# A change to a kernel

A Trainium2 kernel in raw Bass. Each change is traced through the code before it is run; then its result is given, and at the end why.

## The inputs

From the reference program:

~~~python
D_MODEL = 2048
BATCH = 1
SEQ = 512
DEPTH = 1
DEC_BATCH = 8
DEC_SEQ = 8
PAST_LEN = 4096
PAGE_SIZE = 128
CONV_DIM = D_MODEL
CONV_WIDTH = 3
GLA_HEADS = 4
GLA_DK_TOT = D_MODEL // 2
GLA_DV_TOT = D_MODEL
GLA_DK = GLA_DK_TOT // GLA_HEADS
GLA_DV = GLA_DV_TOT // GLA_HEADS
GLA_RANK = 16
GLA_TAU = 16.0
GLA_CHUNK = 64
NORM_EPS = 1e-6
SPLITS = (D_MODEL, D_MODEL, CONV_DIM, CONV_DIM, CONV_DIM, CONV_DIM,
          GLA_DK_TOT, GLA_DK_TOT, GLA_DV_TOT, GLA_DV_TOT, GLA_RANK)
IN_WIDTH = 2 * D_MODEL + 4 * CONV_DIM + 2 * GLA_DK_TOT + 2 * GLA_DV_TOT + GLA_RANK
kernel_name = "hybrid_shortconv_gla_step"
_drawn_inputs = setup_inputs
def setup_inputs(seed: int = 0) -> dict:
    key = jax.random.key(seed)
    ks = jax.random.split(key, 16)
    f32 = jnp.float32
    x_prompt = jax.random.normal(ks[0], (BATCH, SEQ, D_MODEL), f32)
    x_sample = jax.random.normal(ks[1], (DEC_BATCH, DEC_SEQ, D_MODEL), f32)
    state_conv = jax.random.normal(ks[2], (DEPTH, DEC_BATCH, CONV_WIDTH - 1, CONV_DIM), f32)
    state_gla = 0.5 * jax.random.normal(ks[3], (DEPTH, DEC_BATCH, GLA_HEADS, GLA_DK, GLA_DV), f32)
    norm_g = 1.0 + 0.02 * jax.random.normal(ks[4], (DEPTH, D_MODEL), f32)
    w_in = jax.random.normal(ks[5], (DEPTH, D_MODEL, IN_WIDTH), f32) * D_MODEL ** -0.5
    conv_w = jax.random.normal(ks[6], (DEPTH, CONV_WIDTH, CONV_DIM), f32) * CONV_WIDTH ** -0.5
    w_alpha2 = jax.random.normal(ks[7], (DEPTH, GLA_RANK, GLA_DK_TOT), f32) * GLA_RANK ** -0.5
    b_alpha = 0.01 * jax.random.normal(ks[8], (DEPTH, GLA_DK_TOT), f32)
    gla_norm_g = 1.0 + 0.02 * jax.random.normal(ks[9], (DEPTH, GLA_DV), f32)
    w_branch_a = jax.random.normal(ks[10], (DEPTH, CONV_DIM, D_MODEL), f32) * CONV_DIM ** -0.5
    w_branch_b = jax.random.normal(ks[11], (DEPTH, GLA_DV_TOT, D_MODEL), f32) * GLA_DV_TOT ** -0.5
    w_out = jax.random.normal(ks[12], (DEPTH, D_MODEL, D_MODEL), f32) * D_MODEL ** -0.5
    final_norm_g = 1.0 + 0.02 * jax.random.normal(ks[13], (D_MODEL,), f32)
    return {"x_prompt": x_prompt, "x_sample": x_sample, "state_conv": state_conv,
            "state_gla": state_gla, "norm_g": norm_g, "w_in": w_in, "conv_w": conv_w,
            "w_alpha2": w_alpha2, "b_alpha": b_alpha, "gla_norm_g": gla_norm_g,
            "w_branch_a": w_branch_a, "w_branch_b": w_branch_b, "w_out": w_out,
            "final_norm_g": final_norm_g}
def setup_inputs(seed=0):
    import zlib
    import numpy as np
    out = dict(_drawn_inputs(seed))
    spreads = {}
    factors = {'b_alpha': 8.0, 'gla_norm_g': 8.0, 'final_norm_g': 2.773}
    for name, (base, spread) in spreads.items():
        noise = np.random.default_rng([zlib.crc32(name.encode()), seed]).standard_normal(out[name].shape)
        drawn = base * np.exp(spread * noise) if base else spread * noise
        out[name] = __import__('jax').numpy.asarray(drawn.astype(out[name].dtype))
    for name, factor in factors.items():
        out[name] = (out[name] * factor).astype(out[name].dtype)
    return out
~~~

## The kernel

This version passes the check below. Parts that the changes do not touch are left out, as marked.

~~~python
from contextlib import ExitStack
import concourse.bass as bass
from concourse import mybir
ALU = mybir.AluOpType
ACT = mybir.ActivationFunctionType
AX_X = mybir.AxisListType.X
F32 = mybir.dt.float32
F32R = mybir.dt.float32r
U8 = mybir.dt.uint8
P = 128
EPS = 1e-6
TAU = 16.0
# ... lines 13 to 45 left out
NPAIR = PAIR_C + PAIRS_O
# ... lines 47 to 57 left out
def hybrid_kernel(nc, x_prompt, x_sample, state_conv, state_gla, norm_g, w_in, conv_w, w_alpha2,
# ... lines 59 to 61 left out
    D = x_prompt.shape[2]
    TP = x_prompt.shape[1]
    NS, LS = x_sample.shape[0], x_sample.shape[1]
    TS = NS * LS
    T = TP + TS
    H, DK, DV = state_gla.shape[2:]
    RANK = w_alpha2.shape[1]
    KT = D // P
    NT = TP // P
    KK, VV = DK // P, DV // P
    CH = KT // H
    UNIT = KT * P
# ... lines 74 to 79 left out
    S0 = P - TS
    NB = NT + NS
    assert (KT, NT, KK, VV, CH, TS, RANK) == (16, 4, 2, 4, 4, 64, 16)
# ... lines 83 to 97 left out
    o_d = nc.dram_tensor("o_d", [KT, P, T], F32, kind="Internal").ap()
    c_d = nc.dram_tensor("c_d", [P, KT * 2 * NS + 64], F32, kind="Internal").ap()
    gate_d = nc.dram_tensor("gate_d", [2, KT, P, T], F32, kind="Internal").ap()
    ma_d = nc.dram_tensor("ma_d", [KT, P, T], F32, kind="Internal").ap()
# ... lines 102 to 105 left out
    with ctx:
# ... lines 107 to 109 left out
        ctx.enter_context(nc.sbuf_tensor("arena", [P, arena_bytes // 4], F32))
# ... lines 111 to 120 left out
        raw = [put(f"raw{n}", [P, UNIT], F32) for n in range(2)]
        w_hi = [put(f"w_hi{n}", [P, UNIT], F32R) for n in range(2)]
        w_lo = [put(f"w_lo{n}", [P, UNIT], F32R) for n in range(2)]
# ... lines 124 to 139 left out
        conv_state = nc.alloc_sbuf_tensor_at("conv_state", [P, KT, 2 * NS], F32, offset=gate_at)
        mix_at = cursor["at"]
        mix_tile = put("mix_tile", [P, 2, T], F32)
        u_row = nc.alloc_sbuf_tensor_at("u_row", [P, 2, TP + 2], F32, offset=mix_at)
# ... lines 144 to 149 left out
        pair = put("pair", [P, TS], F32)
# ... lines 151 to 155 left out
        act_y = put("act_y", [P, KT, 2, T], F32R)
        y_end = cursor["at"]
        y_f32 = nc.alloc_sbuf_tensor_at("y_f32", [P, KT, 2, T], F32, offset=y_at)
# ... lines 159 to 187 left out
        lr_t = put("lr_t", [P, T], F32)
# ... lines 189 to 195 left out
        q_pad = put("q_pad", [P, 2, KK, 2, TS // 2], F32)
# ... lines 197 to 201 left out
        sq_s = nc.alloc_sbuf_tensor_at("sq_s", [P, VV * TS], F32, offset=kd_one_at)
        assert VV * TS <= DK
# ... lines 204 to 224 left out
        sum_4, state_c = spare(3)[:, 0, :], spare(3)[:, 1, 0:KT * 2 * NS]
        tail_c, vec_c = spare(5)[:, 0, 0:KT * (2 * NS + 2)], spare(5)[:, 1, 0:64]
        tail_rows = [spare(6 + b // 2)[0:2 * NS + 2, b % 2, 0:2 * P] for b in range(4)]
        acc = [ctx.enter_context(nc.psum_tensor(f"acc{n}", [P, 1024], F32)) for n in range(2)]
        bank = ctx.enter_context(nc.psum_tensor("bank", [P, 4, 512], F32))
        A0 = 512 - HALF
        half_bank = [acc[1][:, n * 512:(n + 1) * 512] for n in range(2)]
        b_gram, b_chunk = acc[0][:, 0:512], [acc[0][:, 0:512], acc[0][:, 512:1024]]
        b_keys = b_chunk[1]
        b_out, b_smp = bank[:, 2, :], bank[:, 3, :]
        cbal, cconv, cgla = 0, 8, 8 + 3 * KT
        NVEC = cgla + VV
        G4 = 4
        NXT = (NT + 1) * (KT // G4)
        S = {}
# ... lines 240 to 247 left out
        hi_ready, lo_ready, code_done = sem("hi_ready"), sem("lo_ready"), sem("code_done")
# ... lines 249 to 252 left out
        xt_done, h_hi, h_lo = sem("xt_done"), sem("h_hi"), sem("h_lo")
        lr_saved, lr_split, w2_split, c_out = sem("lr_saved"), sem("lr_split"), sem("w2_split"), sem("c_out")
# ... lines 255 to 297 left out
        START = 1
# ... lines 299 to 319 left out
        def load_unit(sp, u, src, par):
            if u >= 2:
                wait_turn(sp, lo_ready, u - 1 + START)
            k, c = src.shape[1], src.shape[2]
            sp.dma_start(raw[par][:, :].rearrange("p (k c) -> p k c", k=k), src).then_inc(raw_in[par], 16)
        def round_hi(act, u, par, turns):
            act.wait_ge(raw_in[par], 16 * turns)
            if u == 2:
                act.wait_ge(code_done, 1)
            elif u > 2:
                act.wait_ge(half_done, 2 * (u - 2))
# ... lines 331 to 336 stand in the diff
        def y_of(k, b, j):
            return act_y[:, k, b, j * HALF:(j + 1) * HALF]
        def slot_of(slot, b, f32=False):
            if isinstance(slot, int):
                return (x_f32 if f32 else act_x)[:, slot, 1 - b, :, :]
# ... lines 342 to 349 left out
        def psum_of(u):
            if u % 2 == 0:
                return [bank[:, n, 0:HALF] for n in range(3)]
            return [bank[:, 3, 0:HALF], acc[0][:, 0:HALF], acc[0][:, 512:512 + HALF]]
# ... lines 354 to 415 left out
        def _(sp):
# ... lines 417 to 419 left out
            for t in range(1, NT):
                sp.dma_start(x_rows[:, t, :], x_prompt[0, t * P:(t + 1) * P, :]).then_inc(x_in[t], 16)
                if t == 2:
                    sp.wait_ge(zeroed, 1)
                    sp.dma_start(raw[0][:, :].rearrange("p (k c) -> p k c", k=KT)[:, :, 0:RANK],
                                 w_in_k[:, :, c_lr:c_lr + RANK]).then_inc(raw_in[0], 16)
            sp.dma_start(x_rows[0:TS, NT, :], xs_rows).then_inc(x_in[NT], 16)
# ... lines 427 to 468 left out
            for u in range(NPAIR):
# ... lines 470 to 472 left out
                if u == 0:
                    sp.wait_ge(lo_ready, U_O - 1 + START)
# ... lines 475 to 479 left out
                if u == 1:
                    sp.wait_ge(lo_ready, U_O + START)
# ... lines 482 to 495 left out
                if u == 0:
                    sp.wait_ge(lo_ready, U_O + START)
# ... lines 498 to 507 left out
        def _(pool):
            nc.gpsimd.memset(raw[0][:, :], 0.0).then_inc(zeroed, 1)
            pool.dma_start(vec_rows[cbal:cbal + 8, :], b_alpha[0].rearrange("(k p) -> k p", p=P)).then_inc(const_in, 16)
            pool.dma_start(vec_rows[cconv:cconv + 3 * KT, :],
# ... lines 512 to 514 left out
            pool.dma_start(conv_rows[:, :], state_conv[0].rearrange("s r d -> (s r) d")).then_inc(const_in, 16)
            for g in range(2):
                w = TS // 2
                for r in range(0, P, w):
                    pool.dma_start(seq_sel[r:r + w, g * (NS // 2):(g + 1) * (NS // 2)],
                                   const_f32[S0 + g * w:S0 + (g + 1) * w,
# ... lines 521 to 526 stand in the diff
                    pool.dma_start(w2_rows[r0:r0 + RANK, :], w_alpha2[0, :, i * DK:(i + 1) * DK]).then_inc(w2_in, 16)
            nc.gpsimd.memset(w2_rows[:, :], 0.0).then_inc(zeroed, 1)
            pool.wait_ge(zeroed, 2)
            pool.dma_start(reset[:, :], const_f32[:, P:P + T]).then_inc(reset_in, 16)
            load_w2(0)
            pool.wait_ge(cst_ready, 1)
            pool.dma_start(c_d[:, 0:KT * 2 * NS], conv_state[:, :, :].rearrange("p k r -> p (k r)")).then_inc(c_out, 16)
            pool.dma_start(c_d[:, KT * 2 * NS:], cvec[:, :]).then_inc(c_out, 16)
# ... lines 535 to 544 left out
            for h in range(NH):
# ... lines 546 to 567 left out
                if i is not None:
                    w = P if c < NT else TS
# ... lines 570 to 623 left out
            pool.dma_start(state_c, c_d[:, 0:KT * 2 * NS]).then_inc(c_in, 16)
            pool.dma_start(vec_c, c_d[:, KT * 2 * NS:]).then_inc(c_in, 16)
# ... lines 626 to 702 left out
            def load_rows(m):
                cols = slice(m * 2 * P, (m + 1) * 2 * P)
                at = rows_of(m, range(NT + 1))
                for dst, src in ((at[:, 0:NT, :], x_prompt[0].rearrange("(t p) c -> p t c", p=P)[:, :, cols]),
                                 (at[0:S0, NT, :], x_prompt[0, LAST:TP, cols]), (at[S0:P, NT, :], xs_rows[:, cols]),
# ... lines 708 to 730 left out
        MID = TP // 2
# ... lines 732 to 734 left out
        def half_parts(j):
            left = HALF - MID
            if j == 0:
                return (slice(0, MID), slice(0, MID)), (slice(MID, HALF), slice(TP - 1, TP - 1 - left, -1))
            return (slice(0, TP - HALF), slice(TP - 1 - left, MID - 1, -1)), (slice(TP - HALF, HALF), slice(TP, T))
        def queries(tokens, l, turned=False):
            if l == len(LEVELS):
                return tokens
            B = LEVELS[l]
            first = 0 if turned else B
            return tokens.rearrange("p (c n) -> p c n", n=2 * B)[:, :, first:first + B]
        def of_both(tile, l, keys, ref=False):
            B = LEVELS[l]
            at = (0 if keys else MID) + ((B - 1 if keys else B) if ref else 0)
            first = tile[:, at:at + 1]
            return bass.AP(tensor=first.tensor, offset=first.offset,
                           ap=[list(first.ap[0]), [2 * B, MID // (2 * B)],
                               [(MID + 1 if ref else MID + B) if keys else -(MID + 1) if ref else B - MID, 2],
                               [0 if ref else 1, B]])
        def blocks_of(tile, l, keys):
            B = LEVELS[l]
            return tile[:, 0 if keys else MID:MID if keys else TP].rearrange("p (c h n) -> p c h n", h=2, n=B)
        def row_blocks(g):
            W = TS // 2
            return [slice(r, r + W) for r in (S0 + g * W, g * W, P - (g + 1) * W, (1 - g) * W)]
        def prompt_blocks(t, n):
            return t[:, :, 0:TP].rearrange("p k (c n) -> p k c n", n=n)
# ... lines 762 to 769 stand in the diff
            def row_squares(t):
                n = P if t < NT else TS
                act.wait_ge(x_in[t], 16)
                if t:
                    act.wait_ge(sq_done, t)
                A(w_lo[1][0:n, :], x_rows[0:n, t, :], ACT.Square,
                  accum_out=stat[0:n, t:t + 1]).then_inc(sq_done, 1)
            def row_roots(first, last):
                act.wait_ge(sq_done, last + 1)
                A(stat[:, 16 + first:17 + last], stat[:, first:last + 1], ACT.Sqrt, bias=eps[:, :], scale=1.0 / D
# ... lines 780 to 786 left out
            act.wait_ge(eps_set, 1)
            A(stat[:, 40:41], eps[:, :], ACT.Sqrt)
            row_root(0)
            row_root(1)
            for t in range(NT + 1):
                if t == 1:
# ... lines 793 to 809 stand in the diff
                if p in (0, 3, 6):
                    act.wait_ge(piece_in[src][u % 2], 16 * (u // PER_BUF[src] + 1))
                else:
                    act.wait_ge(w_sum, sums_before(g))
                if g >= RING:
                    act.wait_ge(prod_done, g - RING + 1)
                A(ring_hi[g % RING][:, :], piece_of[src][u % 2][:, :], ACT.Copy).then_inc(part_hi, 1)
            def save_half(v):
# ... lines 818 to 828 left out
                elif n < 4:
                    if i and n + j == 0:
                        act.wait_ge(gram_done, NLEVEL * i)
                    for of, to in half_parts(j):
                        if n < 2:
                            ins = A(qk[:, 1, n, to], src[:, of], ACT.Copy)
                        else:
                            ins = A(qk[:, 0, n - 2, to], src[:, of], ACT.Copy, scale=DK ** -0.5)
                    ins.then_inc(half_saved, 1)
                else:
# ... lines 839 to 843 left out
                    for of, to in half_parts(j):
                        ins = A(mix_tile[:, m % 2, to], src[:, of], ACT.Copy)
                    ins.then_inc(half_saved, 1)
            def chunk_outputs(i, c):
# ... lines 848 to 858 left out
                A(o_c[:, c % 2, :, :], ap, ACT.Copy).then_inc(chunk_sq, 1)
            def root(h, i, c):
                w = P if c < NT else TS
# ... lines 862 to 865 left out
            def save_kd(i, n):
# ... lines 867 to 869 left out
                A(kd_rows[:, 2 * n:2 * n + 2, :], b_out, ACT.Copy).then_inc(kd_saved, 1)
            def save_keys(i):
# ... lines 872 to 874 left out
                A(kd_seq[:, :, :], b_keys.rearrange("p (g d) -> p g d", g=2), ACT.Copy).then_inc(key_hi, 1)
            def save_v(i, m):
# ... lines 877 to 879 left out
                two = bank[:, 0:2, :].rearrange("p b c -> p (b c)")
                A(v_rows[:, :, m * P:(m + 1) * P], two[:, 0:NCH * P].rearrange("p (t c) -> p t c", c=P), ACT.Copy
                  ).then_inc(v_saved, 1)
            def seq_values(i):
# ... lines 884 to 886 left out
                for g in range(2):
                    own, under, _, _ = row_blocks(g)
                    A(v2[own, g, :], v_rows[own, NT, :], ACT.Copy)
                    ins = A(v2[under, g, :], v_rows[own, NT, :], ACT.Copy)
                ins.then_inc(v2_hi, 1)
            def mask_keys(i, j):
# ... lines 893 to 897 left out
                A(kd_one[:, :], kd_seq[:, j // (NS // 2), :].bitcast(F32), ACT.Copy, scale=seq_sel[:, j:j + 1]
                  ).then_inc(kd_hi, 1)
            def level_exp(i, l):
                act.wait_ge(lvl_diff, i * len(LEVELS) + l + 1)
                B = LEVELS[l]
# ... lines 903 to 909 left out
            def abs_logits(i):
                act.wait_ge(logits, i + 1)
                for kk in range(KK):
                    b = cvec[:, i * KK + cbal + kk:i * KK + cbal + kk + 1]
                    A(dec[:, kk, 0:TP], (b_smp, b_out)[kk], ACT.Abs, bias=b)
                    ins = A(dec[:, kk, TP:T], b_gram[:, kk * TS:(kk + 1) * TS], ACT.Abs, bias=b)
# ... lines 916 to 930 left out
            for h in range(NH):
# ... lines 932 to 943 left out
                if i is not None:
                    act.wait_ge(seq_mm, i * NS + NS)
                    A(q_state[:, :], b_smp, ACT.Copy).then_inc(inter_saved, 1)
# ... lines 947 to 978 left out
                if h - NH in (-6, -5, -2, -1):
                    q = {-6: 0, -5: 1, -2: 2, -1: 3}[h - NH]
                    act.wait_ge(x_raw, q + 1)
                    A(act_x[:, q, 1, :, :], x_f32[:, q, 0, :, :], ACT.Copy).then_inc(x_hi, 1)
# ... lines 983 to 985 left out
            def save(u, b, dst, p):
                act.wait_ge(prod_done, NPROD * u + p + 1)
                A(dst[:, :], psum_of(u)[b], ACT.Copy).then_inc(part_saved, 1)
# ... lines 989 to 1005 left out
            def save_tails(r):
# ... lines 1007 to 1009 left out
                for b in range(4):
                    ins = A(tail_rows[b], acc[1][0:2 * NS + 2, b * 2 * P:(b + 1) * 2 * P], ACT.Copy)
                ins.then_inc(tail_saved, 1)
            def slice_hi(u, p):
                m = u - PAIR_B
                act.wait_ge(c_made, 2 * m + (1 if p == 4 else 2))
                A(high_at(p), made_at(m, p), ACT.Copy).then_inc(t_hi, 1)
            def rest_hi(n):
# ... lines 1018 to 1030 left out
                A(slot_of(SLOTS[3][p], 0)[:, k0:k1, :], src, ACT.Copy).then_inc(x_hi, 1)
# ... lines 1032 to 1040 left out
            def save_c21(u):
                act.wait_ge(prod_done, NPROD * u + NPROD)
                act.wait_ge(c11_read, u + 1)
                A(mix[u % 2][:, 1, 0:HALF], psum_of(u)[1], ACT.Copy, scale=-1.0).then_inc(c21_act, 1)
            for u in range(NPAIR):
                kind = kind_of(u)
                last = kind_of(u - 1) if u else "branch"
                for p in range(NPROD):
# ... lines 1049 to 1067 left out
                    if p == 0 and last == "c":
                        act.wait_ge(prod_done, NPROD * u)
                        A(c_tile[1][:, 0, :], psum_of(u - 1)[1], ACT.Copy).then_inc(c21_act, 1)
# ... lines 1071 to 1088 left out
                    for h, start in ((1, PAIR_A), (2, PAIR_B)):
                        q = SPLITS[h - 1].get(g - (start - 1) * NPROD)
                        if q is not None:
# ... lines 1092 to 1096 left out
                            A(slot_of(slot, 0), slot_of(slot, 1, True), ACT.Copy).then_inc(x_hi, 1)
                    m = u - PAIR_B
                    if 0 <= m < MADE and p == 5:
                        act.wait_ge(c11_read, u + 1)
                        A(slot_of(SLOTS[3][0], 0)[:, m, :], made_at(m, 0), ACT.Copy).then_inc(x_hi, 1)
# ... lines 1102 to 1117 left out
            def scale_row(t, count):
# ... lines 1119 to 1122 left out
                for _, part in parts_of_row(t):
                    ins = A(part, part, ACT.Copy, scale=stat[:, 24 + t:25 + t])
# ... lines 1125 to 1133 left out
            squares(L, LATE, 1, 2, L + 1, L + 2)
            scale_row(SCALED_BY_ACT[0], 1)
            root_out(LATE, 2)
            scale_row(SCALED_BY_ACT[1], 2)
        @block.tensor
# ... lines 1139 to 1146 stand in the diff
                return mm
            def stay_warm(n):
                for _ in range(n):
                    nc.tensor.transpose(bank[:, 0, 0:P], ident[:, :], ident[:, :])
            def turn_constants():
                pe.wait_ge(const_in, 16 * 13)
                nc.tensor.transpose(bank[:, 1, 256:256 + NVEC], vec_rows[0:NVEC, :], ident[0:NVEC, 0:NVEC])
                for k in range(KT):
                    tr = nc.tensor.transpose(bank[:, 1, k * 2 * NS:(k + 1) * 2 * NS], conv_rows[:, k * P:(k + 1) * P],
                                             ident[0:2 * NS, 0:2 * NS])
                tr.then_inc(cst_t, 1)
            pe.wait_ge(g_in, 16)
            pe.wait_ge(mean_set, 1)
            for b in range(4):
# ... lines 1161 to 1188 stand in the diff
                if i:
                    pe.wait_ge(lvl_merged, NLEVEL * i)
                    pe.wait_ge(kd_saved, 2 * i)
                    if i > 1:
                        pe.wait_ge(inter_saved, i - 1)
                        pe.wait_ge(ssq_ready, NCH * (i - 1))
                for kk in range(KK):
                    w = w2_r[:, kk * P:(kk + 1) * P]
                    nc.tensor.matmul((b_smp, b_out)[kk], w, lr_r[0:LR_END, 0:TP], start=True, stop=True)
                    mm = nc.tensor.matmul(b_gram[:, kk * TS:(kk + 1) * TS], w, lr_r[0:LR_END, TP:T],
                                          start=True, stop=True)
                mm.then_inc(logits, 1)
            def turn_kd(i, n):
# ... lines 1202 to 1208 left out
                for c in range(2):
                    t0 = (n * 2 + c) * P
                    for kk in range(KK):
                        o = (c * KK + kk) * P
                        tr = nc.tensor.transpose(b_out[:, o:o + P], mix_tile[:, kk, t0:t0 + P], ident[:, :])
                        if n == 0:
                            tr = nc.tensor.transpose(b_keys[:, o:o + P], dec[:, kk, c * P:(c + 1) * P], ident[:, :])
                tr.then_inc(kd_turned, 1)
            def turn_v(i, m):
# ... lines 1218 to 1222 left out
                two = bank[:, 0:2, :].rearrange("p b c -> p (b c)")
                for c in range(NCH):
                    t0 = c * P if c < NT else LAST
                    tr = nc.tensor.transpose(two[:, c * P:(c + 1) * P], mix_tile[:, m % 2, t0:t0 + P], ident[:, :])
                tr.then_inc(v_turned, 1)
            def level(i, l):
# ... lines 1229 to 1244 left out
                if l < len(LEVELS) and 2 * LEVELS[l] <= LS:
                    for kk in range(KK):
                        mm = nc.tensor.matmul(b_gram[:, G_S:G_S + TS // 2], dec[:, kk, LAST:T],
                                              queries(dec[:, kk, TP:T], l),
                                              start=(kk == 0), stop=(kk == KK - 1))
                if l == len(LEVELS) - 1:
                    for kk in range(KK):
                        mm = nc.tensor.matmul(b_gram[:, G_S + TS:G_S + 2 * TS], qk[:, 1, kk, LAST:T],
                                              qk[:, 0, kk, TP:T], start=(kk == 0), stop=(kk == KK - 1))
                mm.then_inc(gram_done, 1)
            def pair_queries(i, a):
# ... lines 1256 to 1262 left out
                for b in range(2):
                    for kk in range(KK):
                        r = (b * KK + kk) * (TS // 2)
                        nc.tensor.matmul(b_smp[r:r + TS // 2, :], q_pad[:, a % 2, kk, b, :], state_of(2 * a + b)[:, kk, :],
                                         start=(a == 0), stop=(a == NS // 2 - 1))
            def sample(i, j):
# ... lines 1269 to 1274 left out
                for kk in range(KK):
                    mm = nc.tensor.matmul(bank[:, kk, :], kd_one[:, kk * P:(kk + 1) * P],
# ... lines 1277 to 1303 left out
            def sample_outputs(i, v):
# ... lines 1305 to 1309 left out
                out = b_out[:, v * TS:(v + 1) * TS]
                nc.tensor.matmul(out, q_state[:, v * P:(v + 1) * P], pair[:, :], start=True, stop=False)
                mm = nc.tensor.matmul(out, v_rows[S0:P, NT, v * P:(v + 1) * P], scores[S0:P, TP:T],
# ... lines 1313 to 1315 left out
            def mean(h, i, c):
                w = P if c < NT else TS
                pe.wait_ge(ssq_ready, i * NCH + c + 1)
                pe.wait_ge(half_saved, h + 1)
                nc.tensor.matmul(half_bank[h % 2][:, HALF:HALF + w], mean_w[:, :], ssq[:, 0:w], start=True, stop=True
                                 ).then_inc(mean_mm, 1)
            for h in range(NH):
                u, j = U_BODY + h // 2, h % 2
                par = u % 2
# ... lines 1325 to 1331 stand in the diff
                if j == 0:
                    pe.wait_ge(lo_ready, u + 1 + START)
                i = head_at(h - 1, AT_CHUNK[NT])
# ... lines 1335 to 1340 stand in the diff
                mm.then_inc(half_done, 1)
                i = head_at(h, AT_LOGITS)
                if i is not None:
                    logits_of(i)
                if h == AT_MASKS:
                    pe.wait_ge(neg_part, 1)
                    pe.wait_ge(abs_done, 1)
                    for l in range(len(LEVELS)):
                        tr = nc.tensor.transpose(acc[0][:, l * P:(l + 1) * P], mask_stage[:, l * P:(l + 1) * P],
                                                 ident[:, :])
                    tr.then_inc(cst_t, 1)
# ... lines 1352 to 1373 left out
            def turn_tails(r):
# ... lines 1375 to 1379 left out
                for q in range(KH):
                    t = r * 4 + q % 4 + q // 4 * KH
                    tr = nc.tensor.transpose(acc[1][0:2 * NS + 2, q * P:(q + 1) * P],
                                             tail_c[:, t * (2 * NS + 2):(t + 1) * (2 * NS + 2)], ident[:, :])
                tr.then_inc(tail_turned, 1)
# ... lines 1385 to 1387 left out
            def turn_out(u, n):
# ... lines 1389 to 1397 left out
                for c in range(NT + 1):
                    tr = turned(u, n, c, acc[1][:, c * P:(c + 1) * P])
                tr.then_inc(out_turned, 1)
            def turn_early():
# ... lines 1402 to 1404 left out
                for n in range(2):
                    for c in EARLY:
                        o = (2 * EARLY.index(c) + n) * P
                        tr = turned(NPAIR - 1, n, c, acc[1][:, o:o + P])
                tr.then_inc(out_turned, 1)
                for c in LATE:
                    tr = turned(NPAIR - 1, 0, c, acc[1][:, (4 + c) * P:(5 + c) * P])
                tr.then_inc(out_turned, 1)
            def turn_late():
                pe.wait_ge(c11_read, NPAIR - 1)
                pe.wait_ge(*c21_done(NPAIR - 1))
                for c in LATE:
                    tr = turned(NPAIR - 1, 1, c, bank[:, 0, c * P:(c + 1) * P])
                tr.then_inc(out_turned, 1)
# ... lines 1419 to 1474 left out
        def _(dve):
            V = nc.vector
            dve.sem_inc(lo_ready, START)
# ... lines 1478 to 1500 left out
            def spread_g(b):
                dve.wait_ge(g_spread, b + 1)
                V.tensor_scalar(g_rows[:, b * 512:(b + 1) * 512], bank[:, b, :], float(DV), None, ALU.mult
# ... lines 1504 to 1506 left out
            def scale_rows(t):
                n = P if t < NT else TS
# ... lines 1509 to 1520 left out
            for t in range(NT + 1):
                if t == 1:
                    dve.wait_ge(hi_ready, 1)
                    lr_w = w_hi[0][:, :].rearrange("p (k c) -> p k c", k=KT)
                    V.tensor_tensor(lr_w[:, :, LR_LO:LR_LO + RANK],
                                    raw[0][:, :].rearrange("p (k c) -> p k c", k=KT)[:, :, 0:RANK],
                                    lr_w[:, :, 0:RANK].bitcast(F32), ALU.subtract).then_inc(lo_ready, 1)
                if t < NT:
                    scale_rows(t + 1)
                n = P if t < NT else TS
# ... lines 1531 to 1540 stand in the diff
            V.tensor_scalar(cvec[:, NVEC:NVEC + VV], cvec[:, cgla:cgla + VV], -1.0, None, ALU.mult)
# ... lines 1542 to 1548 stand in the diff
            low, high = (slice(r, r + RANK) for r in LR_ROWS[2:])
            link(V.tensor_copy(scores[code, :], lr_t[code, :]))
            link(V.tensor_copy(lr_r[0:LR_END, :], lr_t[0:LR_END, :]))
            V.tensor_copy(lr_r[high, :], lr_r[code, :].bitcast(F32))
            V.tensor_tensor(lr_r[low, :], scores[code, :], lr_r[code, :].bitcast(F32), ALU.subtract
                            ).then_inc(lr_split, 1)
            def split_w2(i):
# ... lines 1556 to 1559 left out
                V.tensor_tensor(w2_r[high, :], w2_rows[high, :], w2_r[high, :].bitcast(F32), ALU.subtract
                                ).then_inc(w2_split, 1)
            split_w2(0)
            def split_lo(g):
                u, p = g // NPROD, g % NPROD
                dve.wait_ge(part_hi, g + 1)
                V.tensor_tensor(ring_lo[g % RING][:, :], piece_of[SOURCE[p]][u % 2][:, :],
                                ring_hi[g % RING][:, :].bitcast(F32), ALU.subtract).then_inc(part_lo, 1)
            def add_pieces(g):
# ... lines 1569 to 1579 left out
                if p == 4:
                    ins = V.tensor_tensor(a21, a11, a22, ALU.subtract)
# ... lines 1582 to 1586 left out
            def h_diff(q, a, b, step):
                low, high = x_f32[:, q, 0, :, :], x_f32[:, q, 1, :, :]
                if step == 0:
                    link(V.tensor_tensor(low, h_of(*a, 1), h_of(*b, 1), ALU.subtract))
                if step == 1:
                    link(V.tensor_tensor(high, h_of(*a, 0), h_of(*b, 0), ALU.subtract))
# ... lines 1593 to 1595 left out
            def h_neg(q, t, b, step):
                low = x_f32[:, q, 0, :, :]
                if step == 0:
                    link(V.scalar_tensor_tensor(out=low, in0=x_f32[:, t, 0, :, :], scalar=-1.0, in1=h_of(*b, 0),
                                                op0=ALU.mult, op1=ALU.subtract))
                if step == 1:
                    link(V.tensor_tensor(low, low, h_of(*b, 1), ALU.subtract))
                    dve.sem_inc(x_raw, 1)
            def x_low(q):
                V.tensor_tensor(act_x[:, q, 0, :, :], x_f32[:, q, 0, :, :], act_x[:, q, 1, :, :].bitcast(F32),
                                ALU.subtract).then_inc(x_lo, 1)
            def level_diff(i, l):
                if l == 0:
                    dve.wait_ge(kd_turned, 2 * i + 1)
                B = LEVELS[l]
                if l:
                    dve.wait_ge(gram_done, i * NLEVEL + l)
                for kk in range(KK):
                    for keys in (True, False):
                        ins = V.tensor_tensor(blocks_of(dec[:, kk], l, keys), of_both(cum[:, kk], l, keys),
                                              of_both(cum[:, kk], l, keys, True), ALU.subtract)
                    if 2 * B <= LS:
                        c = sample_blocks(cum, 2 * B)[:, kk]
                        ref = c[:, :, B - 1:B].to_broadcast(list(c.shape))
                        ins = V.tensor_tensor(sample_blocks(dec, 2 * B)[:, kk], c, ref, ALU.subtract)
                ins.then_inc(lvl_diff, 1)
            def level_mult(i, l):
                B = LEVELS[l]
# ... lines 1624 to 1626 left out
                for kk in range(KK):
# ... lines 1628 to 1630 left out
                    if 2 * B <= LS:
                        for half in range(2):
                            a, b = (t[:, kk, TP:T].rearrange("p (c n) -> p c n", n=2 * B)[:, :, half * B:(half + 1) * B]
# ... lines 1634 to 1636 left out
            def level_merge(i, l):
                if l == 0:
                    if i:
                        dve.wait_ge(chunk_mm, (i - 1) * NCH + NT)
                    link(V.memset(scores[:, 0:TP], 0.0))
                if l == 3:
                    if i:
                        dve.wait_ge(chunk_mm, i * NCH)
                    link(V.memset(scores[:, TP:T], 0.0))
# ... lines 1646 to 1654 left out
                if l < len(LEVELS) and 2 * LEVELS[l] <= LS:
                    ins = V.copy_predicated(queries(scores[S0:P, TP:T], l), queries(masks[S0:P, l, S0:P], l),
                                            b_gram[S0:P, G_S:G_S + TS // 2].rearrange("p (c n) -> p c n", n=LEVELS[l]))
                if l == len(LEVELS) - 1:
                    link(ins)
                    ins = V.copy_predicated(scores[S0:P, TP:T], masks[S0:P, l + 1, S0:P],
                                            b_gram[S0:P, G_S + TS:G_S + 2 * TS])
                ins.then_inc(lvl_merged, 1)
            def sample_update(i, j):
                dve.wait_ge(seq_mm, i * NS + j + 1)
                for kk in range(KK):
                    st = state_of(j)[:, kk, :]
                    V.scalar_tensor_tensor(out=st, in0=st, scalar=decay_end[:, kk, NT + j:NT + j + 1],
                                           in1=bank[:, kk, :], op0=ALU.mult, op1=ALU.add).then_inc(seq_upd, 1)
            def pad_queries(i, a):
# ... lines 1670 to 1676 left out
                two = qe[:, :, TP + 2 * a * LS:TP + 2 * (a + 1) * LS].rearrange("p k (b c) -> p k b c", b=2)
                V.tensor_copy(q_pad[:, a % 2, :, :, a * LS:(a + 1) * LS], two).then_inc(q_set, 1)
            def key_parts(i):
                dve.wait_ge(key_hi, i + 1)
                V.tensor_tensor(kd_seq[0:S0, :, :], b_keys[0:S0, :].rearrange("p (g d) -> p g d", g=2),
                                kd_seq[0:S0, :, :].bitcast(F32), ALU.subtract).then_inc(seq_kd, 1)
            def seq_values(i):
                dve.wait_ge(v2_hi, i + 1)
                for g in range(2):
                    own, _, by_lo, by_lo2 = row_blocks(g)
                    for rows in (by_lo, by_lo2):
                        ins = V.tensor_tensor(v2[rows, g, :], v_rows[own, NT, :], v2[own, g, :].bitcast(F32),
                                              ALU.subtract)
# ... lines 1690 to 1703 left out
            def sum_squares(i, c):
# ... lines 1705 to 1710 left out
                else:
                    w = TS
# ... lines 1713 to 1715 left out
                    o_s = o_c[:, 0, :, 0:TS]
                    link(V.tensor_copy(o_s, b_out[:, 0:VV * TS].rearrange("p (v t) -> p v t", v=VV)))
                    link(V.tensor_tensor(sq, o_s, o_s, ALU.mult))
                V.tensor_reduce(ssq[:, 0:w], sq.rearrange("p v t -> p t v"), AX_X, ALU.add).then_inc(ssq_ready, 1)
            def normalise(h, i, c):
                w = P if c < NT else TS
# ... lines 1722 to 1727 left out
            def neg_logits(i):
                dve.wait_ge(abs_done, i + 1)
                for kk in range(KK):
                    b = cvec[:, i * KK + cbal + kk:i * KK + cbal + kk + 1]
                    V.tensor_scalar(cum[:, kk, 0:TP], (b_smp, b_out)[kk], b, 0.0, ALU.add, ALU.min)
                    ins = V.tensor_scalar(cum[:, kk, TP:T], b_gram[:, kk * TS:(kk + 1) * TS], b, 0.0, ALU.add, ALU.min)
                ins.then_inc(neg_part, 1)
            def log_decays(i):
                dve.wait_ge(neg_part, i + 1)
                dve.wait_ge(soft_part, i + 1)
                link(V.tensor_tensor(dec[:, :, :], cum[:, :, :], dec[:, :, :], ALU.subtract))
                if i == 0:
                    dve.wait_ge(reset_in, 16)
                for kk in range(KK):
                    for of, to in ((slice(0, MID), slice(0, MID)), (slice(MID, TP), slice(TP - 1, MID - 1, -1)),
                                   (slice(TP, T), slice(TP, T))):
                        ins = V.tensor_tensor_scan(cum[:, kk, to], reset[:, of], dec[:, kk, of], 0.0, ALU.mult, ALU.add)
                ins.then_inc(cum_ready, 1)
            def key_diff(i):
# ... lines 1747 to 1750 left out
                for t0, t1, w, last in ((0, MID, P, P - 1), (MID, TP, P, 0), (TP, T, LS, LS - 1)):
                    for kk in range(KK):
                        c, to = (t[:, kk, t0:t1].rearrange("p (c n) -> p c n", n=w) for t in (cum, mix_tile))
                        ins = V.tensor_tensor(to, c, c[:, :, last:last + 1].to_broadcast(list(c.shape)), ALU.subtract)
                ins.then_inc(kd_diff, 1)
            def decay_keys(i):
                dve.wait_ge(kd_exp, i + 1)
                dve.wait_ge(half_saved, NHALF * i + 4)
                for kk in range(KK):
                    both = [t.rearrange("p (g o t) -> p g o t", g=2, o=1).to_broadcast([P, 2, 4, TS // 2])
                            for t in (mix_tile[:, kk, TP:T], qk[:, 1, kk, TP:T])]
                    V.tensor_tensor(dec[:, kk, 0:2 * P].rearrange("p (g o t) -> p g o t", g=2, o=4), *both, ALU.mult)
                V.tensor_tensor(mix_tile[:, :, 0:TP], mix_tile[:, :, 0:TP], qk[:, 1, :, 0:TP], ALU.mult
                                ).then_inc(kd_ready, 1)
            def all_masks():
                dve.wait_ge(cst_t, 2)
                staged, n = mask_stage[:, :].rearrange("p (l t) -> p l t", t=P), len(LEVELS)
                link(V.tensor_tensor(masks[:, 0:n, :], staged[:, 0:n, :],
                                     acc[0][:, 0:n * P].rearrange("p (l t) -> p l t", t=P), ALU.add))
# ... lines 1770 to 2067 left out
            def first_slice_lo(m):
                dve.wait_ge(x_hi, 4 + 2 * NPROD + m + 1)
                slot = SLOTS[3][0]
                V.tensor_tensor(slot_of(slot, 1)[:, m, :], made_at(m, 0), slot_of(slot, 0)[:, m, :].bitcast(F32),
                                ALU.subtract).then_inc(x_lo, 1)
            def rest_lo(n):
# ... lines 2074 to 2079 left out
                V.tensor_tensor(slot_of(slot, 1)[:, k0:k1, :], src, slot_of(slot, 0)[:, k0:k1, :].bitcast(F32),
                                ALU.subtract).then_inc(x_lo, 1)
# ... lines 2082 to 2108 left out
            first = {"c": conv_c, "x": conv_x, "b": conv_b, "g": close_add, "o": close_add, "ga": gates, "gb": gates}
            dve.wait_ge(half_saved, NH)
            V.memset(u_row[:, :, 0:2], 0.0)
            for u in range(NPAIR):
                kind = kind_of(u)
                last = kind_of(u - 1) if u else "branch"
                for p in range(NPROD):
# ... lines 2116 to 2145 left out
                    for h, start in ((1, PAIR_A), (2, PAIR_B)):
                        q = SPLITS[h - 1].get(g - (start - 1) * NPROD)
                        if q is not None:
                            slot = SLOTS[h][0 if q in AHEAD[h - 1] else q]
                            dve.wait_ge(x_hi, split_count(h - 1, q))
                            V.tensor_tensor(slot_of(slot, 1), slot_of(slot, 1, True), slot_of(slot, 0).bitcast(F32),
                                            ALU.subtract).then_inc(x_lo, 1)
# ... lines 2153 to 2245 left out
~~~

## The check

Each version is built for the chip and then run in the instruction-level simulator with its race detector on. The run must end, and the outputs must be finite and agree with the reference within bounds. A version can fail by a data race, a semaphore race, a deadlock, NaN or inf, wrong values, a read of memory that it has not written, or a refusal by the build. The simulator fills memory that was never written with NaN and refuses most reads of bytes that still belong to an earlier tile.

## Change 1, to the kernel above

~~~diff
--- before.py
+++ after.py
@@ -331,6 +331,8 @@
             nc.scalar.activation(w_hi[par][:, :], raw[par][:, :], ACT.Copy).then_inc(hi_ready, 1)
         def subtract_lo(dve, u, par):
             dve.wait_ge(hi_ready, u + 1)
+            if u == 2:
+                dve.wait_ge(lo_ready, u + START)
             nc.vector.tensor_tensor(w_lo[par][:, :], raw[par][:, :], w_hi[par][:, :].bitcast(F32),
                                     ALU.subtract).then_inc(lo_ready, 1)
         PASSES = ((0, 0), (0, 1), (1, 0))
@@ -521,6 +523,10 @@
                                              P + T + g * (NS // 2):P + T + (g + 1) * (NS // 2)]).then_inc(const_in, 16)
             pool.dma_start(mask_stage, const_f32[:, P + T + NS:P + T + NS + NLEVEL * P]).then_inc(const_in, 16)
             pool.wait_ge(const_in, 16 * 13)
+            pool.wait_ge(hi_ready, 2)
+            pool.wait_ge(lo_ready, 1 + START)
+            nc.gpsimd.tensor_tensor(w_lo[1][:, :], raw[1][:, :], w_hi[1][:, :].bitcast(F32), ALU.subtract
+                                    ).then_inc(lo_ready, 1)
             pool.wait_ge(xt_done, NXT)
             def load_w2(i):
                 for r0 in LR_ROWS:
@@ -762,8 +768,15 @@
         def sample_blocks(t, n):
             return t[:, :, TP:T].rearrange("p k (c n) -> p k c n", n=n)
         def lr_parts(h):
-            prompt = bank[:, 2:4, :].rearrange("p b (q h t) -> p (b q) h t", q=2, h=2)
-            return prompt[:, :, h, :], bank[:, 0, h * TS:(h + 1) * TS]
+            first = bank[:, 2:4, :].rearrange("p b (q h t) -> p (b q) h t", q=2, h=2)
+            w = P + TS
+            return first[:, 0:NT - 1, h, :], bank[:, 0, h * w:(h + 1) * w]
+        def lr_halves():
+            return lr_t[:, 0:TP - P].rearrange("p (c t) -> p c t", c=NT - 1), lr_t[:, TP - P:T]
+        def turned_group(t, g, n):
+            if t == NT:
+                return acc[0][:, g * G4 * n:(g + 1) * G4 * n]
+            return acc[g // 2][:, g % 2 * 512:g % 2 * 512 + G4 * n]
         @block.scalar
         def _(act):
             A = nc.scalar.activation
@@ -793,17 +806,16 @@
                     round_hi(act, 0, 0, 1)
                 if t + 2 <= NT:
                     row_root(t + 2)
-                if t == NT:
+                if t == NT - 1:
                     round_hi(act, 1, 1, 1)
                 n = P if t < NT else TS
                 for g in range(KT // G4):
                     act.wait_ge(xt_done, t * (KT // G4) + g + 1)
                     A(act_y[:, g * G4:(g + 1) * G4, 0, t * P:t * P + n],
-                      acc[g // 2][:, g % 2 * 512:g % 2 * 512 + G4 * n].rearrange("p (k t) -> p k t", k=G4),
-                      ACT.Copy).then_inc(h_hi, 1)
+                      turned_group(t, g, n).rearrange("p (k t) -> p k t", k=G4), ACT.Copy).then_inc(h_hi, 1)
             act.wait_ge(code_done, 1)
-            A(lr_t[:, 0:TP].rearrange("p (c t) -> p c t", c=NT), lr_parts(0)[0], ACT.Copy)
-            A(lr_t[:, TP:T], lr_parts(0)[1], ACT.Copy).then_inc(lr_saved, 1)
+            A(lr_halves()[0], lr_parts(0)[0], ACT.Copy)
+            A(lr_halves()[1], lr_parts(0)[1], ACT.Copy).then_inc(lr_saved, 1)
             def split_hi(g):
                 u, p = g // NPROD, g % NPROD
                 src = SOURCE[p]
@@ -1139,8 +1151,8 @@
         def _(pe):
             pe.wait_ge(ident_in, 16)
             def forget_code(t):
-                n = P if t < NT else TS
-                out = bank[:, 2 + t // 2, t % 2 * 256:t % 2 * 256 + 2 * n] if t < NT else bank[:, 0, 0:2 * n]
+                n = P if t < NT - 1 else P + TS
+                out = bank[:, 2 + t // 2, t % 2 * 256:t % 2 * 256 + 2 * n] if t < NT - 1 else bank[:, 0, 0:2 * n]
                 for k in range(KT):
                     mm = nc.tensor.matmul(out, w_hi[0][:, k * P:(k + 1) * P],
                                           act_y[:, k, :, t * P:t * P + n], start=(k == 0), stop=(k == KT - 1))
@@ -1161,28 +1173,25 @@
                 nc.tensor.matmul(bank[:, b, :], mean_w[0:1, :], g_rows[0:1, b * 512:(b + 1) * 512], start=True, stop=True
                                  ).then_inc(g_spread, 1)
             pe.wait_ge(g_set, 4)
-            WARM = (10, 8, 8, 8, 0)
+            WARM = (10, 8, 8, 0, 0)
             for t in range(NT + 1):
                 n = P if t < NT else TS
                 stay_warm(WARM[t])
+                if t == NT - 1:
+                    turn_constants()
                 pe.wait_ge(x_scaled, t + 1)
                 for g in range(KT // G4):
                     if t:
-                        pe.wait_ge(h_lo, (t - 1) * (KT // G4) + g + 1)
+                        pe.wait_ge(h_lo, (t - 1) * (KT // G4) + (g if t < NT else g // 2) + 1)
                     for k in range(G4):
-                        o = g % 2 * 512 + k * n
-                        tr = nc.tensor.transpose(acc[g // 2][:, o:o + n],
+                        tr = nc.tensor.transpose(turned_group(t, g, n)[:, k * n:(k + 1) * n],
                                                  x_rows[0:n, t, (g * G4 + k) * P:(g * G4 + k + 1) * P],
                                                  ident[0:n, 0:n])
                     tr.then_inc(xt_done, 1)
                 if t == 1:
                     pe.wait_ge(lo_ready, 1 + START)
-                if t:
+                if 0 < t < NT:
                     forget_code(t - 1)
-                if t == NT - 1:
-                    turn_constants()
-            pe.wait_ge(h_lo, NXT)
-            forget_code(NT).then_inc(code_done, 1)
             def logits_of(i):
                 pe.wait_ge(w2_split, i + 1)
                 pe.wait_ge(lr_split, 1)
@@ -1325,7 +1334,7 @@
                 if h >= 2:
                     pe.wait_ge(half_saved, h - 1)
                 else:
-                    pe.wait_ge(h_lo, NXT)
+                    pe.wait_ge(h_lo, (NT - 1) * (KT // G4) + 3 if h == 0 else NXT)
                 i, c = bit_at(h - 2, AT_MEAN)
                 if i is not None:
                     pe.wait_ge(o_ready, i * NCH + c + 1)
@@ -1335,6 +1344,9 @@
                 for k in range(KT):
                     if i is not None and k % 2 and k < 2 * VV:
                         sample_outputs(i, k // 2)
+                    if h == 0 and k == 6:
+                        pe.wait_ge(h_lo, NXT)
+                        forget_code(NT - 1).then_inc(code_done, 1)
                     for n, (a, b) in enumerate(PASSES):
                         mm = nc.tensor.matmul(half_bank[h % 2][:, 0:HALF], (w_hi, w_lo)[a][par][:, k * P:(k + 1) * P],
                                               y_of(k, b, j), start=(k == 0 and n == 0), stop=(k == KT - 1 and n == 2))
@@ -1531,10 +1543,8 @@
                 for g in range(KT // G4):
                     dve.wait_ge(h_hi, t * (KT // G4) + g + 1)
                     hk = act_y[:, g * G4:(g + 1) * G4, :, t * P:t * P + n]
-                    V.tensor_tensor(hk[:, :, 1, :],
-                                    acc[g // 2][:, g % 2 * 512:g % 2 * 512 + G4 * n].rearrange("p (k t) -> p k t", k=G4),
+                    V.tensor_tensor(hk[:, :, 1, :], turned_group(t, g, n).rearrange("p (k t) -> p k t", k=G4),
                                     hk[:, :, 0, :].bitcast(F32), ALU.subtract).then_inc(h_lo, 1)
-            subtract_lo(dve, 1, 1)
             dve.wait_ge(const_in, 16 * 13)
             dve.wait_ge(cst_t, 1)
             link(V.tensor_copy(cvec[:, 0:NVEC], bank[:, 1, 256:256 + NVEC]))
@@ -1542,7 +1552,7 @@
             V.tensor_copy(conv_state[:, :, :].rearrange("p k r -> p (k r)"), bank[:, 1, 0:KT * 2 * NS]
                           ).then_inc(cst_ready, 1)
             dve.wait_ge(lr_saved, 1)
-            lr_p, lr_s = lr_t[:, 0:TP].rearrange("p (c t) -> p c t", c=NT), lr_t[:, TP:T]
+            lr_p, lr_s = lr_halves()
             V.tensor_tensor(lr_p, lr_p, lr_parts(1)[0], ALU.add)
             link(V.tensor_tensor(lr_s, lr_s, lr_parts(1)[1], ALU.add))
             code = slice(0, RANK)
~~~

### Trace

1. Hunks in order.
- H1, `subtract_lo`: for `u == 2` adds `dve.wait_ge(lo_ready, u + START)`.
- H2, GpSimd: takes over the subtract for unit 1 (`raw[1]`, `w_hi[1]`, `w_lo[1]`); waits on `hi_ready`, `lo_ready`, increments `lo_ready`.
- H3: `lr_parts` covers three tiles in banks 2-3 plus 192 columns per half in bank 0; new `lr_halves`, `turned_group` (tile 4 packed into `acc[0]`).
- H4, ScalarE: `round_hi(act, 1, 1, 1)` moves from t=4 to t=3; reads through the new helpers.
- H5, `forget_code`: t=3 covers 192 tokens, output `bank[:, 0, 0:384]`.
- H6, TensorE: `WARM[3]=0`, `turn_constants()` before tile 3, new `h_lo` waits, last `forget_code` removed.
- H7: head h=0 waits `h_lo` 15 in place of 20.
- H8: `forget_code(3)` and `code_done` move into h=0, k=6.
- H9, VectorE: `turned_group`; `subtract_lo(dve, 1, 1)` removed.
- H10: `lr_halves()` for the add.

2. `lo_ready` counts (H1, H2, H9). START gives 1, the VectorE subtract at t=1 gives 2, GpSimd gives 3 after its wait for `1 + START` = 2, unit 2 gives 4. Can different increments meet one value? GpSimd increments only after 2 is seen. VectorE's unit 2 increments only after `u + START` = 3 is seen. Each value has a single source: TensorE's `u + 1 + START` is 3 for u=1, `load_unit` for u=2 waits `u - 1 + START` = 2, for u=3 it waits 3. The removed block held one wait, `hi_ready` 2, which GpSimd repeats. H1 closes this suspicion.

3. The write to `w_lo[1]`. `row_squares` uses `w_lo[1][0:n, :]` as scratch on ScalarE. In the loop `row_root(t + 2)` for row 4 runs at t=2, and `row_roots` waits `sq_done` `last + 1` = 5. The body of `row_root` is left out. `round_hi(1)` at t=3 follows that wait, its `hi_ready` = 2 is what GpSimd waits for, so the squares precede the new write. `raw[1]` is covered by `act.wait_ge(raw_in[par], 16 * turns)` through the same chain. `w_hi[0]` gives count 1 at t=1, `w_hi[1]` count 2 at t=3, unchanged in order.

4. Legality on GpSimd. All three operands are SBUF, so the PSUM ban does not apply. The output is `F32R`. Is a float32r output legal on this engine? The Trainium skill does not say. Neighbours: `pool.wait_ge(xt_done, NXT)` follows, then `memset(w2_rows)`, whose placement is left out.

5. Cycle through the earlier `round_hi(1)`. It needs the load of `raw[1]`, whose issue is left out; for u=1 `load_unit` has no wait. If `raw[1]` or `w_hi[1]` aliased a row of `x_rows` the move would matter, and those offsets are not printed.

6. `turned_group` waits (H3, H6). For t<4 group g uses `acc[g // 2]`, columns `g % 2 * 512` to +512, and waits `h_lo` (t-1)*4+g+1: t=1, g=0 gives 1; t=3, g=3 gives 12. For t=4, n=64, group g takes `acc[0][:, 256g:256g+256]`: g=0,1 lie in the first bank, g=2,3 in the second. The waits are 12+g//2+1 = 13, 13, 14, 14, which release tile 3 groups 0 and 1, the previous users of those two banks. `h_lo` implies `h_hi`. The hand-over from tile 3 is ordered.

7. Sharing inside tile 4. TensorE writes g=0 to columns 0:256 and gives `xt_done` = 17. ScalarE passes `act.wait_ge(xt_done, 17)` and reads columns 0:256. TensorE's wait for g=1 is `h_lo` 13, already met, so it writes columns 256:512 of the same 2 KiB bank with no wait on `h_hi` 17 or `h_lo` 17. Then ScalarE, after `xt_done` 18, reads 256:512, while VectorE, after `h_hi` 17, reads 0:256 of that bank. Neither waits on the other. All 128 partitions are involved, so every quadrant is shared. The same holds for g=2,3 in the second bank at counts 19 and 20. In the passing code each group had a bank of its own, columns 0:256 of four banks. Does a different column range make this safe? The Trainium skill, "PSUM — Partial Sum Buffer", states that two engines on one bank and quadrant at once collide, reads against reads included and at disjoint columns too, and that guards must go by bank. No printed line orders these pairs: a bank conflict, TensorE write against ScalarE read first.

8. Head h=0 (H7). It writes `half_bank[0]` = `acc[1][:, 0:512]`, last read by tile 3 group 2, `h_lo` 15; tile 4 no longer uses `acc[1]`. It reads `y_of(k, b, 0)`, tokens 0:HALF. HALF is left out; two halves over T=576 suggest 288, tiles 0-2, done at `h_lo` 12. That is covered by 15. At h=1 the wait is 20, covering group 3 (16) and tokens to 576. Nothing open here.

9. `forget_code` (H5, H8). Calls at t=1,2,3 run tiles 0,1,2 into bank 2 columns 0:256, bank 2 256:512, bank 3 0:256. `forget_code(2)` reads tile 2, ordered by the wait 12 at t=3, g=3. `forget_code(3)` reads tokens 384:576 after `h_lo` 20 and writes 384 columns of bank 0, within 512. It sits inside the open group of h=0, but that group is in `acc[1]`, a different bank, so its `start` clears other written-bits. Bank 0 was last read by `spread_g`, before `g_set` 4.

10. `lr` views (H3, H4, H10). `first` is [P, 4, 2, 128]; `0:3` matches `lr_t[:, 0:384]` as three by 128. The fourth block, which `forget_code` no longer writes, is skipped. `bank[:, 0, h*192:(h+1)*192]` matches `lr_t[:, 384:576]`, with the two `b` halves laid out 192 apart as the matmul streams them. ScalarE reads after `code_done`, VectorE after `lr_saved`, so these shared banks are ordered.

11. Cycle through `code_done`. TensorE reaches k=6 after `h_lo` 15, `lo_ready` 3 (for u=1) and `h_lo` 20. GpSimd needs `const_in`, `hi_ready` 2 and `lo_ready` 2, all before ScalarE's `code_done` wait. `U_BODY` is left out; were it 2, `round_hi(2)` waiting on `code_done` would close a cycle, but `half_done` `2 * (u - 2)` for u=3 fits a first unit of 1. `round_hi(2)` overwrites `w_hi[0]` only after `code_done`. No printed cycle.

12. `turn_constants` earlier. It writes bank 1 after `g_set` 4 and `const_in`; VectorE reads after `cst_t` 1. `stay_warm` uses bank 0 only. Ordered.

13. Weighing. Steps 2, 6, 8-12 close. Step 4 is an open possibility of refusal that no printed line or rule decides. Step 7 is an unordered pair on every schedule: the transposes of group 1 against ScalarE's read of group 0 in one bank of `acc[0]`, then ScalarE against VectorE. The bytes are disjoint, so a pass needs a detector that ignores banks. The forecast is a data race by PSUM bank conflict at tile 4.

Verdict before the run: it fails with a data race (chance of passing: 20 in 100).

### Result

The version failed with a data race.

~~~text
PsumBankConflict: PSUM bank conflict (core 0): Activation READ(acc0) and the earlier PE WRITE(acc0) both use PSUM bank 0, partitions 0-31, and nothing orders them: the earlier instruction is PE instruction #167 and engine Activation is only synchronized with PE instructions through #163.
Prior Instruction I-5842 :  PE Matmult out=[dt.float32@acc0_set+448:[[1024, 128], [1, 64]]] in=[dt.float32@ident_67_set:[[128, 64], [1, 64]], dt.float32@x_rows_93_set+9088:[[10240, 64], [1, 128]]] start_tensor_calc=True stop_tensor_calc=True is_transpose=True tile_size=(64, 128) tile_position=(0, 0)  update:S[xt_done]++1
Current Instruction I-1810 : ACT Activation wait:S[xt_done]>=17 out=[dt.float32r@act_y_84_set+512:[[18432, 128], [1152, 4], [1, 64]]] in=[dt.float32@acc0_set:[[1024, 128], [1, 256]], 0, 1, 0] func=ActivationFunctionType.Copy  update:S[h_hi]++1
~~~

## Trying a fix

Step 7 found this. PE #167, ending group 1 at `acc0`+448, is the unordered write; the Activation read [1, 256] waits for `xt_done` 17 and covers PE through #163. Both readers must wait for the bank's second group; holding TensorE instead would delay head 0.

~~~diff
--- before.py
+++ after.py
@@ -811,5 +811,5 @@
                 n = P if t < NT else TS
                 for g in range(KT // G4):
-                    act.wait_ge(xt_done, t * (KT // G4) + g + 1)
+                    act.wait_ge(xt_done, t * (KT // G4) + (g if t < NT else g // 2 * 2 + 1) + 1)
                     A(act_y[:, g * G4:(g + 1) * G4, 0, t * P:t * P + n],
                       turned_group(t, g, n).rearrange("p (k t) -> p k t", k=G4), ACT.Copy).then_inc(h_hi, 1)
@@ -1542,5 +1542,5 @@
                 n = P if t < NT else TS
                 for g in range(KT // G4):
-                    dve.wait_ge(h_hi, t * (KT // G4) + g + 1)
+                    dve.wait_ge(h_hi, t * (KT // G4) + (g if t < NT else g // 2 * 2 + 1) + 1)
                     hk = act_y[:, g * G4:(g + 1) * G4, :, t * P:t * P + n]
                     V.tensor_tensor(hk[:, :, 1, :], turned_group(t, g, n).rearrange("p (k t) -> p k t", k=G4),
~~~

At tile 4 ScalarE waits for `xt_done` 18, 18, 20, 20 and VectorE for `h_hi` 18, 18, 20, 20. Each bank is then written whole, read by ScalarE, and only then read by VectorE. All counts come from TensorE's and ScalarE's own increments, none of which needs the delayed reads, so no cycle arises. The remaining risk is a second fault behind this one, in the moved subtract or the early head 0, where left-out aliases may matter. Chance of passing: 80 in 100.

The patched version passed the check.

The pass confirms that the reported conflict is gone; the two hunks were not tested singly, and nothing was run on a chip. The patch cures the fault and keeps the packed layout. Groups 0 and 2 lose their copies' overlap with the next group's transposes. "must wait" is too strong: holding TensorE also orders the pair. "none of which needs the delayed reads" is false: ScalarE's delayed copies of groups 0 and 2 give `h_hi` 17 and 19, and its counts 18 and 20 come after them. There is still no cycle, because TensorE's tile 4 transposes wait only for `x_scaled` 5, which VectorE gives before its tile 3 subtracts, and for `h_lo` 13 and 14, which tile 3 gives.

## Why change 1 failed

The rule is in the Trainium skill, "PSUM — Partial Sum Buffer": two engines on one bank and quadrant collide even at disjoint columns. Before the change each group had a bank of its own, so waits counted per group were enough. By that page a chip would raise a collision error and could return wrong reads wherever the two accesses overlap in time (not run).

The trace in hindsight. The forecast was right. Step 7 decided it and named the reported pair.

Step 7's second pair, ScalarE against VectorE in one bank, is not reported; the patched version orders it by VectorE's wait on `h_hi`. The patched version keeps the GpSimd subtract, so step 4's doubt about the `F32R` output is settled for the build and simulator, and its pass met no fault from the aliasing of step 5 or the cycle of step 11. Steps 3 (`row_root`), 5, 8 (HALF = 288) and 11 (`U_BODY`) rested on left-out lines or inference.

To carry over. When a change packs several TensorE outputs into one PSUM bank that ScalarE or VectorE reads group by group, check the waits per bank and quadrant, not per column range: each write must be ordered against the reads of the neighbouring group, and readers on different engines against each other.
